# A change to a kernel

A Trainium2 kernel in raw Bass. Each change is traced through the code before it is run; then its result is given, and at the end why.

## The inputs

From the reference program:

~~~python
D_MODEL = 1024
BATCH = 1
SEQ = 512
DEPTH = 2
N_EVEN = (DEPTH + 1) // 2
N_ODD = DEPTH // 2
ALPHA = (2 * DEPTH) ** 0.25
BETA = (8 * DEPTH) ** -0.25
LN_EPS = 1e-5
MLSTM_HEADS = 4
RET_HEADS = 4
HEAD_DIM = D_MODEL // 8
MLSTM_W = MLSTM_HEADS * HEAD_DIM
RET_W = RET_HEADS * HEAD_DIM
CHUNK = 128
CONV_WIDTH = 4
IN0_SPLITS = (MLSTM_W, 2 * MLSTM_W, 3 * MLSTM_W, 4 * MLSTM_W,
              4 * MLSTM_W + MLSTM_HEADS, 4 * MLSTM_W + 2 * MLSTM_HEADS,
              4 * MLSTM_W + 2 * MLSTM_HEADS + RET_W,
              4 * MLSTM_W + 2 * MLSTM_HEADS + 2 * RET_W,
              4 * MLSTM_W + 2 * MLSTM_HEADS + 3 * RET_W)
IN0_COLS = 4 * MLSTM_W + 2 * MLSTM_HEADS + 4 * RET_W
DIL_HEADS = 8
DIL_DH = D_MODEL // 16
DIL_W = DIL_HEADS * DIL_DH
DIL_CONFIGS = ((128, 1), (512, 4), (2048, 16))
IN1_COLS = len(DIL_CONFIGS) * 3 * DIL_W
N_EXPERTS = 32
N_GROUPS = 4
EXPERTS_PER_GROUP = N_EXPERTS // N_GROUPS
TOP_K = 2
D_EXPERT = D_MODEL // 4
MOE_BLOCK = 128
def setup_inputs(seed: int = 0) -> dict:
    key = jax.random.key(seed)
    ks = jax.random.split(key, 18)
    f32 = jnp.float32
    def nrm(k, shape, scale):
        return jax.random.normal(k, shape, f32) * scale
    return {
        "x": nrm(ks[0], (BATCH, SEQ, D_MODEL), 1.0),
        "w_in_even": nrm(ks[1], (N_EVEN, D_MODEL, IN0_COLS), D_MODEL ** -0.5),
        "i_bias": nrm(ks[2], (N_EVEN, MLSTM_HEADS), 0.1),
        "f_bias": jnp.linspace(3.0, 6.0, MLSTM_HEADS)[None] + nrm(ks[3], (N_EVEN, MLSTM_HEADS), 0.1),
        "conv_w": nrm(ks[4], (N_EVEN, CONV_WIDTH, 2 * MLSTM_W), CONV_WIDTH ** -0.5),
        "conv_b": nrm(ks[5], (N_EVEN, 2 * MLSTM_W), 0.02),
        "mlstm_norm_g": 1.0 + nrm(ks[6], (N_EVEN, MLSTM_W), 0.02),
        "ret_norm_g": 1.0 + nrm(ks[7], (N_EVEN, RET_W), 0.02),
        "w_out_even": nrm(ks[8], (N_EVEN, MLSTM_W + RET_W, D_MODEL), (MLSTM_W + RET_W) ** -0.5 * BETA),
        "w_in_odd": nrm(ks[9], (N_ODD, D_MODEL, IN1_COLS), D_MODEL ** -0.5),
        "w_out_odd": nrm(ks[10], (N_ODD, DIL_W, D_MODEL), DIL_W ** -0.5 * BETA),
        "router_w": nrm(ks[11], (D_MODEL, N_EXPERTS), D_MODEL ** -0.5),
        "router_bias": nrm(ks[12], (N_EXPERTS,), 0.01),
        "w_gate": nrm(ks[13], (DEPTH, N_EXPERTS, D_MODEL, D_EXPERT), D_MODEL ** -0.5),
        "w_up": nrm(ks[14], (DEPTH, N_EXPERTS, D_MODEL, D_EXPERT), D_MODEL ** -0.5),
        "w_down": nrm(ks[15], (DEPTH, N_EXPERTS, D_EXPERT, D_MODEL), D_EXPERT ** -0.5 * BETA),
        "ln_g": 1.0 + nrm(ks[16], (DEPTH, 2, D_MODEL), 0.02),
        "ln_b": nrm(ks[17], (DEPTH, 2, D_MODEL), 0.02),
    }
def setup_inputs(seed=0):
    import zlib
    import numpy as np
    out = dict(_drawn_inputs(seed))
    spreads = {}
    factors = {'i_bias': 200.0, 'conv_b': 3.12, 'ret_norm_g': 3.468}
    for name, (base, spread) in spreads.items():
        noise = np.random.default_rng([zlib.crc32(name.encode()), seed]).standard_normal(out[name].shape)
        drawn = base * np.exp(spread * noise) if base else spread * noise
        out[name] = __import__('jax').numpy.asarray(drawn.astype(out[name].dtype))
    for name, factor in factors.items():
        out[name] = (out[name] * factor).astype(out[name].dtype)
    return out
~~~

## The kernel

This version passes the check below. Parts that the changes do not touch are left out, as marked.

~~~python
import concourse.bass as bass
from concourse import mybir
from contextlib import ExitStack, contextmanager
class Count:
    def __init__(self, eng, name="count"):
        self.eng, self.reg = eng, eng.alloc_register(name)
    def wait(self, sem, value, met):
        self.eng.reg_mov(self.reg, value)
        value = self.eng.snap(self.reg)
        self.eng.wait_ge(met, 1)
        self.eng.wait_ge(sem, value)
class Order:
    def __init__(self, eng, sem, count=None):
        self.eng, self.sem, self.n, self.loop = eng, sem, 0, None
        self.count = count or Count(eng)
    def __call__(self, ins, plain=False):
        self.n += 1
        ins.then_inc(self.sem, 1)
        value = self.n if self.loop is None else self.loop + self.n
        if plain:
            self.count.wait(self.sem, value, self.sem)
        else:
            self.eng.wait_ge(self.sem, value)
    @contextmanager
    def rolled(self, i, per_iter, iters):
        start = self.n
        self.loop, self.n = i * per_iter + start, 0
        yield
        assert self.n == per_iter, f"{self.n} links per iteration, not {per_iter}"
        self.loop, self.n = None, start + per_iter * iters
def trunk(nc, x, w_in_even, i_bias, f_bias, conv_w, conv_b, mlstm_norm_g, ret_norm_g, w_out_even,
# ... lines 32 to 34 left out
    ALU, ACT, AX = mybir.AluOpType, mybir.ActivationFunctionType, mybir.AxisListType
    ds = bass.ds
    P = 128
    T, D = x.shape[1], x.shape[2]
    NT, KT = T // P, D // P
    HD = D // 8
    NH = 4
    VW = HD + 1
    DH = D // 16
    E, EG = w_gate.shape[1], 8
    F = w_gate.shape[3]
    B = 64
    NBLK = 48
    NPAIR = NBLK // 2
    NCOL = NPAIR + 4
    EMPTY = 4096
    ALPHA = 4.0 ** 0.25
    EPS = 1e-5
    BIG = 1e30
    C = 512
    SCALE = HD ** -0.5
    OFF = (0, 512, 896, 1152)
    IN_QR = 4 * NH * HD + 2 * NH
    GATE0 = 4 * NH * HD
    LOG_GAMMA = [-0.03174869831458027, -0.01574835696813892, -0.007843177461025893, -0.003913899321136329]
    SLOPES = [2.0 ** -(h + 1) for h in range(8)]
    ctx = ExitStack()
    with ctx:
        KB = 1024
        BASE = 20 * KB
        class Zone:
            def __init__(self, start, size):
                self.at, self.end = start, start + size
            def take(self, name, shape, dt):
                n = 1
                for s in shape[1:]:
                    n *= s
                n *= 2 if dt == bf16 else 4
                t = nc.alloc_sbuf_tensor_at(name, shape, dt, offset=self.at)
                self.at += (n + 31) // 32 * 32
                assert self.at <= self.end, name
                return t
        const = Zone(BASE, 18 * KB)
        ident = const.take("ident", [P, P], f32)
        dist = const.take("dist", [P, T], f32)
        mask = const.take("mask", [P, P], f32)
        near = const.take("near", [P, 2, 256], f32)
        before = const.take("before", [P, P], bf16)
# ... lines 83 to 103 left out
        XZ = BASE + 34 * KB
# ... lines 105 to 123 left out
        R = BASE + 66 * KB
# ... lines 125 to 212 left out
        bank = [ctx.enter_context(nc.psum_tensor(f"bank{i}", [P, 512], f32)) for i in range(8)]
        y_rows = [nc.dram_tensor(f"y_rows{i}", [2 * T, D], f32).ap() for i in range(2)]
        SR = 8 * DH + 16
        far = nc.dram_tensor("far_rows", [T, SR], f32).ap()
        def sem(name):
            return ctx.enter_context(nc.semaphore(name))
        x_in, gate_in, cw_in, gb_in, gn_in, rw_in = (sem(s) for s in
            ("x_in", "gate_in", "cw_in", "gb_in", "gn_in", "rw_in"))
# ... lines 221 to 238 left out
        mbd_ready, o_read, yn_ready, y_done = (sem(s) for s in
            ("masked_m_ready", "heads_out_read", "head_normed", "y_done"))
        ln_nmr, ln_norm, ln_scaled = (sem(s) for s in ("ln_coeffs", "ln_normed", "ln_scaled"))
        ln_out = [sem("ln_out_even_tiles"), sem("ln_out_odd_tiles")]
        hi_ready, lo_ready = sem("h_hi_ready"), sem("h_lo_ready")
# ... lines 244 to 272 left out
        def unit_src(w, row0, col):
            return w[row0:row0 + 4 * P, col].rearrange("(k p) c -> p k c", p=P)
        def perm(ap):
            return ap.rearrange("p (j a) -> p a j", a=4)
        def wait_ln(eng, n, t):
            eng.wait_ge(ln_out[t % 2], 2 * n + t // 2 + 1)
        def mlstm_out(par, t):
            return bank[6 + par][:, t * VW:(t + 1) * VW] if t < 3 else bank[3 * par + 2][:, 256:256 + VW]
        block = ctx.enter_context(nc.Block())
        @block.sync
        def _(sp):
            sp.dma_start(h[:, :, :], x[0].rearrange("(t p) d -> p t d", p=P)).then_inc(x_in, 16)
            def load_unit(u, slot, w, row0, col):
                sp.wait_ge(w_lo, u + 1)
                sp.dma_start(raw[slot][:, :, :], unit_src(w, row0, col)).then_inc(raw_in[slot], 16)
            def load_ln(n):
                for t in (2, 3) if n else ():
                    wait_ln(sp, n - 1, t)
                for i, w in enumerate((ln_g, ln_b)):
                    sp.dma_start(lngb[:, i, :], w[n // 2, n % 2:n % 2 + 1, :].to_broadcast([P, D]))\
                      .then_inc(ln_in, 16)
            def load_gate_up(l, par, experts, done):
                for b, e in enumerate(experts):
                    for i, w in enumerate((w_gate, w_up)):
                        sp.dma_start(wgu[:, par, b, i, :, :].rearrange("p k f -> p (k f)"),
                                     w[l][ds(e, 1)].rearrange("a (p k) f -> p (a k f)", p=P)).then_inc(done, 16)
            def load_down(l, par, experts, done):
                for b, e in enumerate(experts):
                    sp.dma_start(wd[:, par, b, :, :].rearrange("p k n -> p (k n)"),
                                 w_down[l][ds(e, 1)].rearrange("a (p k) n -> p (a k n)", p=P)).then_inc(done, 16)
            def early_down(l):
                for par in range(2):
                    load_down(l, par, (2 * par, 2 * par + 1), wd_in[l][par])
            def early_gate_up(l):
                for par in range(2):
                    load_gate_up(l, par, (2 * par, 2 * par + 1), wgu_in[l][par])
# ... lines 309 to 312 left out
                def block_experts(j):
                    return [sp.value_load(be[0:1, ds(j + b, 1)], min_val=0, max_val=E - 1) for b in range(2)]
# ... lines 315 to 332 left out
            def load_y(l):
                sp.wait_ge(moe_done[l], 1)
                for t in range(NT):
                    sp.dma_start(y2[t][:, :], y_rows[l][2 * t * P:2 * (t + 1) * P, :]
                                 .rearrange("(p c) d -> p (c d)", c=2)).then_inc(y2_in[t], 16)
# ... lines 338 to 388 left out
        def _(pool):
            link = Order(pool, pool_o)
            column_reg = pool.alloc_register("column")
            def column(value):
                pool.reg_mov(column_reg, value)
                return pool.snap(column_reg, min_val=0, max_val=NCOL - 1)
            pool.memset(wif_hi[:, :, :].bitcast(f32), 0.0)
            pool.memset(wif_lo[:, :, :].bitcast(f32), 0.0).then_inc(gate_zero, 1)
            for t in (ident, mask):
                pool.memset(t[:, :], 0.0)
            pool.memset(before[:, :], 1.0)
# ... lines 400 to 408 left out
            for i in range(8):
                pool.memset(nslope[:, i:i + 1], -SLOPES[i])
                pool.memset(thr[:, i:i + 1], float(B * i))
            exact = dict(allow_small_or_imprecise_dtypes=True)
            pool.iota(dist[:, :], pattern=[[1, T]], base=0, channel_multiplier=-1, **exact)
            pool.iota(row128[:, :], pattern=[[1, P]], base=0, channel_multiplier=0, **exact)
            link(pool.iota(dst_of[:, :, :], pattern=[[1, 2], [2 * P, NT]], base=-EMPTY,
                           channel_multiplier=2, **exact))
            pool.affine_select(out=ident[:, :], in_=ident[:, :], compare_op=ALU.not_equal, fill=1.0,
                               base=0, pattern=[[-1, P]], channel_multiplier=1)
            pool.affine_select(out=mask[:, :], in_=mask[:, :], compare_op=ALU.is_ge, fill=BIG,
# ... lines 420 to 422 left out
            pool.affine_select(out=sel4[:, :, :], in_=sel4[:, :, :], compare_op=ALU.not_equal, fill=1.0,
                               base=0, pattern=[[-1, NH], [0, P]], channel_multiplier=1)
            pool.affine_select(out=dist[:, :], in_=dist[:, :], compare_op=ALU.is_ge, fill=BIG,
                               base=0, pattern=[[1, T]], channel_multiplier=-1)
            link(pool.iota(near[:, 0, :], pattern=[[-1, 256]], base=P, channel_multiplier=1, **exact))
# ... lines 428 to 446 left out
                def tap(m, n):
                    return cw[:, ds(i, 1), m:m + 1].rearrange("p a b -> p (a b)").to_broadcast([P, n])
# ... lines 449 to 460 left out
            def masked_m(pair):
                for par in range(2):
                    n = 2 * pair + par
                    if pair == 3:
                        pool.wait_ge(d_ready, n - 1)
                    pool.tensor_tensor(
                        mbd[par][:, :, :], mb[:, n - NH, :].rearrange("p (j t) -> p j t", t=P),
                        mask[:, None, :].to_broadcast([P, NT, P]), ALU.add).then_inc(mbd_ready, 1)
            def head_gain(pair):
                for par in range(2):
                    n = 2 * pair + par
                    pool.wait_ge(yn_ready, n + 1)
                    hd, branch = n % NH, 1 - n // NH
                    dst = og[:, branch, :, hd * HD:(hd + 1) * HD]
                    other = dst if branch else gn[:, 0:1, hd * HD:(hd + 1) * HD].to_broadcast([P, NT, HD])
                    pool.tensor_tensor(dst, hm[par][:, :, :], other, ALU.mult).then_inc(y_done, 1)
            pool.wait_ge(mb_sb, 2)
# ... lines 478 to 483 left out
            def ln_shift(n):
                pool.wait_ge(ln_in, 32 * (n + 1))
                for t in (0, 2):
                    pool.wait_ge(ln_scaled, 2 * n + t // 2 + 1)
                    pool.tensor_tensor(h[:, t, :], h[:, t, :], lngb[:, 1, :], ALU.add).then_inc(ln_out[0], 1)
            def dispatch(l):
                def scatter(par, rows_of):
                    pool.indirect_dma_start(
                        out=y_rows[l], out_offset=bass.IndirectOffsetOnAxis(ap=sidx[par][:, 0:1], axis=0),
                        in_=rows_of, in_offset=None,
                        bounds_check=2 * T - 1, oob_is_err=False).then_inc(y_out[l][par], 16)
# ... lines 495 to 507 left out
                with pool.Fori(0, iters) as it, moved.rolled(it, 2, 0):
                    for par in range(2):
# ... lines 510 to 512 left out
                        link.count.wait(y_out[l][par], 16 * it + 16, consts)
                        moved(pool.tensor_copy(sidx[par][:, :], td[:, ds(col, 1)]), plain=True)
                        scatter(par, yt[par][:, :])
                for par in range(2):
# ... lines 517 to 524 left out
            def stage_q(hp, par, first=False):
                rr = slice(64 * par, 64 * par + 64)
                ins = None if first else pool.tensor_copy(qz[par][rr, :, :], q3[rr, :, ds(hp, 1), :].rearrange("p g a t -> p (g a) t"))
                if not first:
                    ins.then_inc(qz_ready, 1)
                if isinstance(hp, int):
                    pool.wait_ge(qz_ready, 2 * hp + par + 1)
                else:
                    link.count.wait(qz_ready, 2 * hp + (par + 1), consts)
                pool.tensor_tensor(bh[par][:, :, :], near[:, :, :],
                                   nslope[:, None, ds(2 * hp + par, 1)].to_broadcast([P, 2, 256]), ALU.mult)\
                    .then_inc(bh_ready, 1)
            stage_q(0, 0, first=True)
            pool.wait_ge(bh_ready, 1)
            stage_q(0, 1)
# ... lines 540 to 554 left out
        def _(act):
# ... lines 556 to 570 left out
            def split_xt(base, tiles):
                for k in tiles:
                    act.wait_ge(xt_ps, base + k + 1)
                    act.activation(xt_hi[:, k, :], bank[k][:, :], ACT.Copy).then_inc(xt_h, 1)
            def split_unit(u, slot):
                act.wait_ge(raw_in[slot], u * 8 + (16 - 8 * slot) if not isinstance(u, int)
                            else 16 * (u // 2 + 1))
                act.wait_ge(unit_done, u + 1)
                act.activation(wh[slot][:, :, :], raw[slot][:, :, :], ACT.Copy).then_inc(w_hi, 1)
            def evacuate(c, dsts, scale=1.0):
                act.wait_ge(unit_done, 2 * c + 4)
                for dst, src in dsts:
                    ins = act.activation(dst, src, ACT.Copy, scale=scale)
                ins.then_inc(ev_a, 1)
# ... lines 585 to 594 left out
            with act.Fori(0, 2) as j:
                for i in range(4):
# ... lines 597 to 601 left out
                    elif i == 2:
                        dsts = [(v[:, ds(j, 1), b, :, 0:HD].rearrange("p a h e -> p (a h) e"),
                                 bank[st + b][:, :].rearrange("p (h e) -> p h e", e=HD)) for b in range(2)]
                    else:
                        dsts = [(og[:, ds(j, 1), b, :].rearrange("p a t -> p (a t)"), bank[st + b][:, :])
                                for b in range(2)]
# ... lines 608 to 617 left out
            def stage_k(pair):
                for par in range(2):
                    n = 2 * pair + par
                    if pair:
                        act.wait_ge(s_ready, n - 1)
                    act.activation(ks[par][:, :], qk[:, 1 - n // NH, 1, n % NH, :], ACT.Copy, scale=SCALE)\
                       .then_inc(ks_ready, 1)
            def decays(pair):
                for par in range(2):
# ... lines 627 to 629 left out
                    if n < NH:
                        act.activation(dd[par][:, 0:T], dist[:, :], ACT.Exp, scale=lgam[:, n:n + 1])\
                           .then_inc(d_ready, 1)
                        continue
# ... lines 634 to 660 left out
            def ln_normalise(n):
                act.wait_ge(ln_nmr, n + 1)
                for t in range(NT):
                    act.activation(h[:, t, :], h[:, t, :], ACT.Identity, scale=rstd[:, t:t + 1],
                                   bias=nmr[:, t:t + 1]).then_inc(ln_norm, 1)
# ... lines 666 to 679 left out
            def experts(l):
                def keep_rows(n, half):
                    act.wait_ge(xg_tr[l], 2 * n + (half + 1))
                    act.activation(xgt[:, 4 * half:4 * half + 2, :], bank[0][:, :].rearrange("p (k t) -> p k t", k=2),
                                   ACT.Copy).then_inc(xgt_a[l], 1)
                def silu(q, par):
                    act.wait_ge(gu_done[l], q + (par + 3))
                    act.wait_ge(hh_ready[l], q + (par + 1))
                    act.activation(sg[par][:, :], bank[2 + par][:, 0:F], ACT.Silu).then_inc(sg_ready[l], 1)
                def hidden_t(q, par):
                    act.wait_ge(ht_tr[l], q + (par + 3))
                    act.wait_ge(dn_done[l], q + (par + 1))
                    act.activation(htt[par][:, :, :], bank[4][:, 0:2 * P].rearrange("p (k t) -> p k t", t=P),
                                   ACT.Copy).then_inc(ht_sb[l], 1)
                def y_gated(q, par, it):
                    act.wait_ge(dn_done[l], q + (par + 3))
                    act.wait_ge(y_out[l][par], 16 * it + 16)
                    act.activation(yt[par][:, 0:512], bank[5][:, :], ACT.Copy,
                                   scale=gt[:, ds(q + par, 1)]).then_inc(ya_ready[l], 1)
                for half in range(2):
                    keep_rows(0, half)
                act.wait_ge(tb_ready, l + 1)
                iters = act.value_load(ni[0:1, 1:2], min_val=1, max_val=NBLK // 4)
                with act.Fori(0, iters) as it:
                    q = 2 * it
                    silu(q, 0)
                    silu(q, 1)
                    for par in range(2):
                        keep_rows(it + 1, par)
                        hidden_t(q, par)
                        y_gated(q, par, it)
# ... lines 711 to 717 left out
            def odd_evac(c, st, dst, src_of, scale=1.0):
                evacuate(c, [(dst(b), src_of(bank[st + b][:, :])) for b in range(2)], scale)
            def q_scale(i):
                return 1.0 if i else DH ** -0.5
            for i, t in enumerate((q3, k3)):
                split_unit(U_ODD + 2 * i + 2, 0)
# ... lines 724 to 736 left out
            def exps(hp, k):
                lay = k % 2
                act.wait_ge(nm_ready, 4 * hp + (k + 1))
                for t in range(NT):
                    cols = slice(P, 256) if (lay == 0 and t == 0) else slice(0, 256)
                    ins = act.activation(sc[lay][:, t, cols], sc[lay][:, t, cols], ACT.Exp,
                                         bias=nm[lay][:, t:t + 1],
                                         accum_out=dn[:, lay, t, ds(2 * hp + k // 2, 1)])
                ins.then_inc(p_ready, 1)
            def keep_weights(hp, k):
                lay = k % 2
                act.wait_ge(t_ready, 4 * hp + (k + 1))
                act.wait_ge(o2_ready, 4 * hp + (k + 1))
                lo = P if lay == 0 else 0
                act.activation(ptt[lay][:, 0:2, :].rearrange("p a c -> p (a c)")[:, lo:512],
                               bank[4][:, lo:512], ACT.Copy).then_inc(pta, 1)
            def pair_steps(hp, last):
                for k in range(4):
                    if not (last and k == 3):
                        exps(hp, k + 1)
                    keep_weights(hp, k)
            exps(0, 0)
            with act.Fori(0, 3) as hp:
                pair_steps(hp, False)
            pair_steps(3, True)
            act.wait_ge(mx_ready, 1)
            link(act.activation(w1[:, :, :], w1[:, :, :], ACT.Exp))
# ... lines 764 to 770 left out
        def _(dve):
# ... lines 772 to 778 left out
            def split_xt(base, tiles):
                for k in tiles:
                    dve.wait_ge(xt_h, base + k + 1)
                    dve.tensor_tensor(xt_lo[:, k, :], bank[k][:, :], xt_hi[:, k, :], ALU.subtract)\
                       .then_inc(xt_l, 1)
            def split_unit(u, slot):
                dve.wait_ge(w_hi, u + 1)
                dve.tensor_tensor(wl[slot][:, :, :], raw[slot][:, :, :], wh[slot][:, :, :], ALU.subtract)\
                   .then_inc(w_lo, 1)
            def evacuate(c, dsts, scale=None):
                dve.wait_ge(unit_done, 2 * c + 4)
                for dst, src in dsts:
                    ins = (dve.tensor_scalar(dst, src, scale, None, ALU.mult) if scale
                           else dve.tensor_copy(dst, src))
                ins.then_inc(ev_d, 1)
            def rsqrt(var, n):
                y, w, s = rstd[:, 0:n], nwt[:, 0:n], nmr[:, 0:n]
                link(dve.tensor_scalar(s, var, EPS, None, ALU.add))
                link(dve.tensor_scalar(y.bitcast(i32), s.bitcast(i32), -0.5, 1597463007.0, ALU.mult, ALU.add))
                for _ in range(3):
                    link(dve.scalar_tensor_tensor(w, y, -0.5, y, ALU.mult, ALU.mult))
                    link(dve.tensor_tensor(w, w, s, ALU.mult))
                    link(dve.scalar_tensor_tensor(y, w, 1.5, y, ALU.add, ALU.mult))
# ... lines 802 to 835 left out
            with dve.Fori(0, 2) as j:
                for i in range(4):
# ... lines 838 to 842 left out
                    elif i == 2:
                        dsts = [(v[:, ds(j, 1), b, :, 0:HD].rearrange("p a h e -> p (a h) e"),
                                 bank[st + b][:, :].rearrange("p (h e) -> p h e", e=HD)) for b in (2, 3)]
                    else:
                        dsts = [(og[:, ds(j, 1), b, :].rearrange("p a t -> p (a t)"), bank[st + b][:, :])
                                for b in (2, 3)]
# ... lines 849 to 856 left out
            def weigh(pair):
                for par in range(2):
# ... lines 859 to 867 left out
                    for kb in range(NT):
                        w = T - P * kb
                        o = 0 if n < NH else OFF[kb]
                        ins = dve.tensor_tensor(pt[pair % 2][par][:, OFF[kb]:OFF[kb] + w], src[kb], dd[par][:, o:o + w],
                                                ALU.mult)
                    ins.then_inc(pt_ready, 1)
            def pair_stats(src_of):
                for c in range(8):
                    ins = dve.bn_stats(stat[:, c, :], src_of(c // NT, c % NT))
                link(ins)
                for c in range(8):
                    ins = dve.bn_aggr(mv[:, c, :], stat[:, c, :])
                link(ins)
                rsqrt(mv[:, :, 1], 8)
            def pair_normalise(pair, src_of):
                for par in range(2):
                    if pair:
                        dve.wait_ge(y_done, 2 * pair + par - 1)
                    for t in range(NT):
                        c = NT * par + t
                        ins = dve.tensor_scalar(hm[par][:, t, :], src_of(par, t), mv[:, c, 0:1], rstd[:, c:c + 1],
                                                ALU.subtract, ALU.mult)
                    ins.then_inc(yn_ready, 1)
                dve.wait_ge(yn_ready, 2 * pair + 2)
            def finish_retention(pair):
                def out_of(par, t):
                    return bank[6 + par][:, t * HD:(t + 1) * HD]
                dve.wait_ge(o_ready, 2 * pair + 2)
                pair_stats(out_of)
                pair_normalise(pair, out_of)
                dve.tensor_copy(nwt[:, 0:1], rstd[:, 0:1]).then_inc(o_read, 1)
# ... lines 899 to 933 left out
            def tile_stats(t, s):
                return dve.bn_stats(stat[:, 2 * t + s, :], h[:, t, s * C:(s + 1) * C])
            def residual(chunk, units, st, half):
                dve.wait_ge(unit_done, units + 2)
                for t in range(NT):
                    hs = h[:, t, half * C:(half + 1) * C]
                    ins = dve.scalar_tensor_tensor(hs, hs, ALPHA, bank[st + t][:, :], ALU.mult, ALU.add)
                ins.then_inc(ev_d, 1)
                dve.wait_ge(ev_d, chunk + 1 + 2)
                for t in range(NT):
                    ins = tile_stats(t, half)
                link(ins)
            def layer_norm(n):
# ... lines 947 to 950 left out
                dve.scalar_tensor_tensor(nmr[:, 0:NT], mv[:, 0:NT, 0], -1.0, rstd[:, 0:NT], ALU.mult, ALU.mult)\
                   .then_inc(ln_nmr, 1)
                dve.wait_ge(ln_in, 32 * (n + 1))
                for t in range(NT):
                    dve.wait_ge(ln_norm, 4 * n + t + 1)
                    ins = dve.tensor_tensor(h[:, t, :], h[:, t, :], lngb[:, 0, :], ALU.mult)
                    if t % 2 == 0:
                        ins.then_inc(ln_scaled, 1)
                    else:
                        link(ins)
                        dve.tensor_tensor(h[:, t, :], h[:, t, :], lngb[:, 1, :], ALU.add).then_inc(ln_out[1], 1)
# ... lines 962 to 1050 left out
            def experts(l, made):
                def keep_rows(n, half):
                    dve.wait_ge(xg_tr[l], 2 * n + (half + 1))
                    dve.tensor_copy(xgt[:, 4 * half + 2:4 * half + 4, :],
                                    bank[1][:, :].rearrange("p (k t) -> p k t", k=2)).then_inc(xgt_d[l], 1)
                def hidden(q, par):
                    dve.wait_ge(sg_ready[l], q + (par + 1))
                    dve.wait_ge(ht_tr[l], q + (par + 1))
                    dve.tensor_tensor(hh[par][:, :], sg[par][:, :], bank[2 + par][:, F:2 * F], ALU.mult)\
                       .then_inc(hh_ready[l], 1)
                def y_gated(q, par, it):
                    dve.wait_ge(dn_done[l], q + (par + 3))
                    dve.wait_ge(y_out[l][par], 16 * it + 16)
                    dve.tensor_scalar(yt[par][:, 512:D], bank[6][:, :], gt[:, ds(q + par, 1)], None, ALU.mult)\
                       .then_inc(yd_ready[l], 1)
                for half in range(2):
                    keep_rows(0, half)
                dve.wait_ge(tb_ps, l + 1)
                tb = bank[6]
                dve.tensor_scalar(td[:, :], tb[:, 0:NCOL], float(EMPTY), None, ALU.add)
                dve.tensor_copy(gt[:, :], tb[:, NCOL:2 * NCOL]).then_inc(tb_ready, 1)
                picks(l, made, 2)
                iters = dve.value_load(ni[0:1, 1:2], min_val=1, max_val=NBLK // 4)
                with dve.Fori(0, iters) as it, made.rolled(it, 4, 0):
                    q = 2 * it
                    hidden(q, 0)
                    hidden(q, 1)
                    keep_rows(it + 1, 0)
                    y_gated(q, 0, it)
                    keep_rows(it + 1, 1)
                    picks(l, made, q + 4)
                    y_gated(q, 1, it)
            def add_experts(l):
                for t in range(NT):
                    dve.wait_ge(y2_in[t], 16 * (l + 1))
                    link(dve.scalar_tensor_tensor(h[:, t, :], h[:, t, :], ALPHA, y2[t][:, 0:D], ALU.mult, ALU.add))
                    link(dve.tensor_tensor(h[:, t, :], h[:, t, :], y2[t][:, D:2 * D], ALU.add))
                    for s in range(2):
                        ins = tile_stats(t, s)
                link(ins)
            split_xt(8, range(KT))
            split_unit(U_WOUT + 2, 0)
            split_unit(U_WOUT + 3, 1)
            residual(8, U_WOUT + 2, 0, 0)
            residual(9, U_WOUT + 4, 4, 1)
            layer_norm(0)
            made = Order(dve, pick_o[0], link.count)
            route(0, made)
            experts(0, made)
            add_experts(0)
            layer_norm(1)
            for u in range(2):
                split_xt(16, range(4 * u, 4 * u + 4))
                split_unit(U_ODD + u, u)
            def odd_evac(c, st, dst, src_of, scale=None):
                evacuate(c, [(dst(b), src_of(bank[st + b][:, :])) for b in (2, 3)], scale)
            def q_scale(i):
                return None if i else DH ** -0.5
            for i, t in enumerate((q3, k3)):
                split_unit(U_ODD + 2 * i + 2, 0)
                odd_evac(10 + i, 4 * i, lambda b: t[:, 0, b, :], lambda s: s, q_scale(i))
                split_unit(U_ODD + 2 * i + 3, 1)
            with dve.Fori(1, 3) as g:
                for i, t in enumerate((q3, k3)):
                    split_unit(4 * g + (U_ODD + 2 * i + 2), 0)
                    odd_evac(2 * g + (10 + i), 4 * i,
                             lambda b: t[:, ds(g, 1), b, :].rearrange("p g (a j) -> p (g a) j", a=4),
                             perm, q_scale(i))
                    split_unit(4 * g + (U_ODD + 2 * i + 3), 1)
            for g in range(3):
                split_unit(U_ODDV + 2 * g + 2, 0)
                odd_evac(16 + g, 4 * (g % 2), lambda b: v3[:, g, b, :], lambda s: s)
                split_unit(U_ODDV + 2 * g + 3, 1)
            dve.wait_ge(unit_done, U_WOUT2 + 2)
            dve.memset(qz[0][64:P, :, :], 0.0)
            dve.memset(qz[1][0:64, :, :], 0.0)
            dve.wait_ge(ev_d, 19 + 2)
            dve.wait_ge(ev_a, 17 + 2)
            dve.tensor_copy(qz[0][0:64, :, :], q3[0:64, :, 0, :]).then_inc(qz_ready, 1)
            def biased(hp, k):
                lay, hd = k % 2, 2 * hp + k // 2
                if lay == 0:
                    dve.wait_ge(bh_ready, hd + 1)
                if isinstance(hp, int):
                    dve.wait_ge(s2_ready, 4 * hp + k + 3)
                else:
                    link.count.wait(s2_ready, 4 * hp + (k + 3), consts)
                for t in range(NT):
                    c = slice(P, 256) if (lay == 0 and t == 0) else slice(0, 256)
                    bk = bank[2 * lay + t // 2][:, 256 * (t % 2):256 * (t % 2) + 256]
                    ins = dve.tensor_tensor_reduce(out=sc[lay][:, t, c], in0=bk[:, c], in1=bh[k // 2 % 2][:, lay, c],
                                                   scale=1.0, scalar=-3.0e38, op0=ALU.add, op1=ALU.max,
                                                   accum_out=mm[lay][:, t:t + 1])
                link(ins)
                dve.tensor_scalar(nm[lay][:, :], mm[lay][:, :], -1.0, None, ALU.mult).then_inc(nm_ready, 1)
                dve.tensor_copy(ms[:, lay, :, ds(hd, 1)].rearrange("p t a -> p (t a)"), mm[lay][:, :])\
                   .then_inc(sb_ready, 1)
            def keep_weights(hp, k):
                dve.wait_ge(t_ready, 4 * hp + (k + 1))
                dve.wait_ge(o2_ready, 4 * hp + (k + 1))
                dve.tensor_copy(ptt[k % 2][:, 2:4, :].rearrange("p a c -> p (a c)"), bank[5][:, :])\
                   .then_inc(ptd, 1)
            def keep_out(hp, k):
                par, lay = k // 2, k % 2
                dve.wait_ge(o2_ready, 4 * hp + (k + 3))
                dve.wait_ge(qz_ready, 2 * hp + 2)
                dve.tensor_copy(
                    q3[:, lay, ds(hp, 1), :].rearrange("p g (t u c) -> p (g t) u c", t=NT, u=2)[:, :, par, :],
                    bank[6 + lay][:, 0:NT * DH].rearrange("p (t c) -> p t c", c=DH)).then_inc(oe_ready, 1)
            def pair_steps(hp, last):
                for k in range(4):
                    if not (last and k == 3):
                        biased(hp, k + 1)
                    keep_weights(hp, k)
                    if k:
                        keep_out(hp, k - 1)
                keep_out(hp, 3)
            biased(0, 0)
            with dve.Fori(0, 3) as hp, link.rolled(hp, 4, 3):
                pair_steps(hp, False)
            pair_steps(3, True)
            dve.wait_ge(far_in, 32)
            m1, d1, m2, d2 = ms[:, 0, :, :], dn[:, 0, :, :], me[:, :, 0:8], me[:, :, 8:16]
            dve.wait_ge(p_ready, 16)
            link(dve.tensor_tensor(mx[:, :, :], m1, m2, ALU.max))
            link(dve.tensor_tensor(w1[:, :, :], m1, mx[:, :, :], ALU.subtract))
            dve.tensor_tensor(w2[:, :, :], m2, mx[:, :, :], ALU.subtract).then_inc(mx_ready, 1)
            dve.wait_ge(we_ready, 1)
            link(dve.tensor_tensor(dsum[:, :, :], w1[:, :, :], d1, ALU.mult))
            link(dve.tensor_tensor(mx[:, :, :], w2[:, :, :], d2, ALU.mult))
            link(dve.tensor_tensor(dsum[:, :, :], dsum[:, :, :], mx[:, :, :], ALU.add))
            link(dve.reciprocal(dsum[:, :, :], dsum[:, :, :]))
            link(dve.tensor_tensor(w1[:, :, :], w1[:, :, :], dsum[:, :, :], ALU.mult))
            dve.tensor_tensor(w2[:, :, :], w2[:, :, :], dsum[:, :, :], ALU.mult).then_inc(wn_ready, 1)
            def near_out(hp):
                return q3[:, 0, hp, :].rearrange("p (t u c) -> p t u c", t=NT, u=2)
            for hp in range(4):
                ins = dve.tensor_tensor(near_out(hp), near_out(hp),
                                        w1[:, :, 2 * hp:2 * hp + 2, None].to_broadcast([P, NT, 2, DH]), ALU.mult)
            link(ins)
            for hp in range(4):
                dve.wait_ge(far_scaled, hp + 1)
                o2 = q3[:, 2, :, 2 * DH * hp:2 * DH * (hp + 1)].rearrange("p t (u c) -> p t u c", u=2)
                dve.tensor_tensor(near_out(hp), near_out(hp), o2, ALU.add).then_inc(yo_ready, 1)
            split_xt(24, range(4))
            residual(19, U_WOUT2 + 1, 4, 0)
            residual(20, U_WOUT2 + 2, 0, 1)
            layer_norm(2)
            made = Order(dve, pick_o[1], link.count)
            route(1, made)
            experts(1, made)
            add_experts(1)
            layer_norm(3)
        @block.tensor
        def _(pe):
            pe.sem_inc(unit_done, 2)
            pe.sem_inc(s2_ready, 2)
            pe.sem_inc(o2_ready, 2)
            for l in range(2):
                pe.sem_inc(gu_done[l], 2)
                pe.sem_inc(dn_done[l], 2)
                pe.sem_inc(ht_tr[l], 2)
            def transpose_tiles(nk, src):
                for k in range(nk):
                    for t in range(NT):
                        ins = pe.transpose(bank[k][:, t * P:(t + 1) * P], src(k, t), ident[:, :])
                    ins.then_inc(xt_ps, 1)
            def unit(u, slot, half, out_of, x_cols=None, nk=8, xt_from=None):
                pe.wait_ge(w_lo, u + 3)
                if xt_from is not None:
                    pe.wait_ge(xt_l, xt_from + min(4 * (half + 1), nk))
                for i in range(4):
                    for kk in range(4):
                        k = 4 * half + kk
                        for n, (xp, wp) in enumerate(((xt_hi, wh), (xt_hi, wl), (xt_lo, wh))):
                            if x_cols is None:
                                a, b = wp[slot][:, kk, i * P:(i + 1) * P], xp[:, k, :]
                            else:
                                a, b = x_cols(xp, k, i), wp[slot][:, kk, :]
                            ins = pe.matmul(out_of(i), a, b, start=(k == 0 and n == 0),
                                            stop=(k == nk - 1 and n == 2))
                ins.then_inc(unit_done, 1)
            def in_order(xp, k, i):
                return xp[:, k, i * P:(i + 1) * P]
            def by_residue(xp, k, i):
                return perm(xp[:, k, :])[:, i, :]
            def chunk(c, a, u, st, x_cols=None, xt_from=None):
                pe.wait_ge(ev_d, c + 1)
                if a is not None:
                    pe.wait_ge(ev_a, a + 1)
                for half in range(2):
                    unit(u + half, half, half, lambda i: bank[st + i][:, :], x_cols, xt_from=xt_from)
            pe.wait_ge(consts, 1)
            pe.wait_ge(x_in, 16)
            transpose_tiles(KT, lambda k, t: h[:, t, k * P:(k + 1) * P])
            pe.wait_ge(cw_in, 32)
            pe.wait_ge(xt_l, KT)
            for k in range(8):
                ins = pe.transpose(bank[6][:, 5 * k:5 * k + 5], cwr[0:5, k * P:(k + 1) * P], ident[0:5, 0:5])
            ins.then_inc(cw_ps, 1)
            pe.wait_ge(gate_lo, 1)
            for k in range(KT):
                for n, (xp, wp) in enumerate(((xt_hi, wif_hi), (xt_hi, wif_lo), (xt_lo, wif_hi))):
                    ins = pe.matmul(bank[7][:, :], wp[:, k, :], xp[:, k, :], start=(k == 0 and n == 0),
                                    stop=(k == KT - 1 and n == 2))
            ins.then_inc(gate_tr, 1)
            with pe.Fori(0, 2) as j:
                chunk(4 * j, 4 * j, 8 * j, 0)
                pe.wait_ge(rows_ready, 1)
                pe.wait_ge(cw_sb, 1)
                chunk(4 * j + 1, 4 * j + 1, 8 * j + 2, 4)
                chunk(4 * j + 2, 4 * j + 2, 8 * j + 4, 0, in_order)
                chunk(4 * j + 3, 4 * j + 3, 8 * j + 6, 4, in_order)
            pe.wait_ge(ev_a, 7 + 2)
            pe.wait_ge(ev_d, 7 + 2)
            for i in range(NH):
                ins = pe.matmul(bank[i][:, :], sel4[0:4, i, :], mrow[0:4, :], start=True, stop=True)
            ins.then_inc(mb_ps, 1)
            pe.wait_ge(ev_a, 8 + 2)
            pe.wait_ge(ev_d, 8 + 2)
            for t in range(NT):
                ins = pe.transpose(bank[4][:, 64 * t:64 * t + 64], rows[:, t * P:(t + 1) * P], ident[0:64, 0:64])
            ins.then_inc(uc_ps, 1)
            pe.wait_ge(mb_sb, 2)
            pe.wait_ge(uc_sb, 1)
            def scores(pair):
                for par in range(2):
                    n = 2 * pair + par
                    pe.wait_ge(ks_ready, n + 1)
                    if pair:
                        pe.wait_ge(pt_ready, n - 1)
                    b = 3 * par
                    dst = (bank[b][:, :], bank[b + 1][:, 0:384], bank[b + 2][:, 0:256], bank[b + 1][:, 384:512])
                    for kb in range(NT):
                        ins = pe.matmul(dst[kb], ks[par][:, kb * P:(kb + 1) * P],
                                        qk[:, 1 - n // NH, 0, n % NH, kb * P:T], start=True, stop=True)
                    ins.then_inc(s_ready, 1)
            def mix(pair):
                for par in range(2):
                    n = 2 * pair + par
                    pe.wait_ge(pt_ready, n + 1)
                    if pair:
                        pe.wait_ge(o_read, pair)
                    for t in range(NT):
                        if n < NH:
                            dst, width = bank[6 + par][:, t * HD:(t + 1) * HD], HD
                        else:
                            dst, width = mlstm_out(par, t), VW
                        for kb in range(t + 1):
                            c = OFF[kb] + (t - kb) * P
                            ins = pe.matmul(dst, pt[pair % 2][par][:, c:c + P], v[:, 1 - n // NH, kb, n % NH, 0:width],
                                            start=(kb == 0), stop=(kb == t))
                    ins.then_inc(o_ready, 1)
            scores(0)
            for pair in range(4):
                if pair < 3:
                    scores(pair + 1)
                mix(pair)
            pe.wait_ge(y_done, 8)
            pe.wait_ge(o_read, 4)
            transpose_tiles(KT, lambda k, t: og[:, k // 4, t, (k % 4) * HD:(k % 4 + 1) * HD])
            chunk(8, None, U_WOUT, 0, in_order, xt_from=KT)
            chunk(9, None, U_WOUT + 2, 4, in_order)
            def router(l):
                pe.wait_ge(rw_in, 32)
                def logits(t):
                    pe.wait_ge(rt_sb, NT * l + t + 1)
                    for k in range(KT):
                        ins = pe.matmul(bank[4][:, t * E:(t + 1) * E], ht[:, k, t * P:(t + 1) * P], rw[:, k, :],
                                        start=(k == 0), stop=(k == KT - 1))
                    return ins
                for t in range(NT):
                    wait_ln(pe, 2 * l, t)
                    if t >= 2:
                        pe.wait_ge(rt_sb, NT * l + t - 1)
                    for k in range(KT):
                        ins = pe.transpose(bank[2 * (t % 2) + k // 4][:, (k % 4) * P:(k % 4 + 1) * P],
                                           h[:, t, k * P:(k + 1) * P], ident[:, :])
                    ins.then_inc(rt_ps, 1)
                    if t:
                        logits(t - 1)
                logits(NT - 1).then_inc(lg_ps, 1)
                pe.wait_ge(oh_ready, l + 1)
                for t in range(NT):
                    for s in range(t + 1):
                        ins = pe.matmul(bank[5][:, t * E:(t + 1) * E], (before if s == t else ones_bf)[:, :],
                                        ohs[:, s, :], start=(s == 0), stop=(s == t))
                for s in range(NT):
                    ins = pe.matmul(bank[5][:, P:P + E], ones_bf[:, :], ohs[:, s, :],
                                    start=(s == 0), stop=(s == NT - 1))
                ins.then_inc(cnt_ps, 1)
            def experts(l):
                pe.wait_ge(lo_ready, NT * (l + 1))
                def rows(n, half):
                    pe.wait_ge(pick_ready[l], n + 1)
                    if not (isinstance(n, int) and half == 0):
                        pe.wait_ge(xgt_a[l], 2 * n + half)
                        pe.wait_ge(xgt_d[l], 2 * n + half)
                    for k in range(4):
                        for t in range(NT):
                            for i, part in enumerate((h_hi, h_lo)):
                                ins = pe.matmul(bank[k // 2][:, (k % 2) * 2 * P:(k % 2 + 1) * 2 * P],
                                                part[:, t, 4 * half + k:D:KT], pick[:, t, :],
                                                start=(t == 0 and i == 0), stop=(t == NT - 1 and i == 1))
                    ins.then_inc(xg_tr[l], 1)
                def gate_up(q, par, it):
                    pe.wait_ge(xgt_a[l], q + 2)
                    pe.wait_ge(xgt_d[l], q + 2)
                    pe.wait_ge(hh_ready[l], q + (par + 1))
                    pe.wait_ge(wgu_in[l][par], 64 * it + 64)
                    for k in range(KT):
                        for b in range(2):
                            ins = pe.matmul(bank[2 + par][B * b:B * (b + 1), :], xgt[:, k, P * par + B * b:P * par + B * (b + 1)],
                                            wgu[:, par, b, :, k, :], start=(k == 0), stop=(k == KT - 1))
                    ins.then_inc(gu_done[l], 1)
                def down(q, par, it):
                    pe.wait_ge(hh_ready[l], q + (par + 3))
                    for k in range(2):
                        ins = pe.transpose(bank[4][:, k * P:(k + 1) * P], hh[par][:, k:F:2], ident[:, :])
                    ins.then_inc(ht_tr[l], 1)
                    pe.wait_ge(tb_ready, l + 1)
                    pe.wait_ge(ht_sb[l], q + (par + 1))
                    pe.wait_ge(wd_in[l][par], 32 * it + 32)
                    pe.wait_ge(ya_ready[l], q + (par + 1))
                    pe.wait_ge(yd_ready[l], q + (par + 1))
                    for n in range(2):
                        for k in range(2):
                            for b in range(2):
                                ins = pe.matmul(bank[5 + n][B * b:B * (b + 1), :], htt[par][:, k, B * b:B * (b + 1)],
                                                wd[:, par, b, k, n * 512:(n + 1) * 512],
                                                start=(k == 0), stop=(k == 1))
                    ins.then_inc(dn_done[l], 1)
                for half in range(2):
                    rows(0, half)
                pe.wait_ge(ab_ready, l + 1)
                for c in range(8):
                    ins = pe.matmul(bank[6][:, 0:2 * NCOL], aoh[:, c, :], bv[:, c, :],
                                    start=(c == 0), stop=(c == 7))
                ins.then_inc(tb_ps, 1)
                pe.wait_ge(blk_ready, l + 1)
                iters = pe.value_load(ni[0:1, 1:2], min_val=1, max_val=NBLK // 4)
                pe.wait_ge(first_right, l + 1)
                with pe.Fori(0, iters) as it:
                    q = 2 * it
                    gate_up(q, 0, it)
                    gate_up(q, 1, it)
                    for par in range(2):
                        rows(it + 1, par)
                        down(q, par, it)
            router(0)
            experts(0)
            for t in (2, 3):
                wait_ln(pe, 1, t)
            pe.wait_ge(moe_done[0], 1)
            transpose_tiles(KT, lambda k, t: h[:, t, k * P:(k + 1) * P])
            for i in range(2):
                chunk(10 + i, 8 + i, U_ODD + 2 * i, 4 * i, xt_from=2 * KT)
            with pe.Fori(1, 3) as g:
                for i in range(2):
                    chunk(2 * g + (10 + i), 2 * g + (8 + i), 4 * g + (U_ODD + 2 * i), 4 * i)
            for g in range(3):
                chunk(16 + g, 14 + g, U_ODDV + 2 * g, 4 * (g % 2), by_residue if g else in_order)
            pe.wait_ge(ev_a, 17 + 2)
            pe.wait_ge(ev_d, 19 + 2)
            def pair_tile(hp, g, cols):
                return k3[:, g, ds(hp, 1), cols].rearrange("p a t -> p (a t)")
            def odd_scores(hp, k):
                par, lay, pair = k // 2 % 2, k % 2, hp + k // 4
                pe.wait_ge(qz_ready, 2 * hp + (k // 2 + 1))
                for t in range(NT):
                    blk = slice(t * P, (t + 1) * P)
                    bk = bank[2 * lay + t // 2][:, 256 * (t % 2):256 * (t % 2) + 256]
                    if lay == 0 and t == 0:
                        ins = pe.matmul(bk[:, P:256], qz[par][:, 0, blk], pair_tile(pair, 0, blk),
                                        start=True, stop=True)
                    elif lay == 0:
                        ins = pe.matmul(bk, qz[par][:, 0, blk], pair_tile(pair, 0, slice((t - 1) * P, (t + 1) * P)),
                                        start=True, stop=True)
                    else:
                        for g in (1, 2):
                            ins = pe.matmul(bk[:, (g - 1) * P:g * P], qz[par][:, g, blk],
                                            pair_tile(pair, g, blk), start=True, stop=True)
                ins.then_inc(s2_ready, 1)
            def weights_t(hp, k):
                lay = k % 2
                pe.wait_ge(p_ready, 4 * hp + (k + 1))
                for t in range(NT):
                    for c in range(2):
                        if lay == 0 and t == 0 and c == 0:
                            continue
                        ins = pe.transpose(bank[4 + t // 2][:, 256 * (t % 2) + c * P:256 * (t % 2) + (c + 1) * P],
                                           sc[lay][:, t, c * P:(c + 1) * P], ident[:, :])
                ins.then_inc(t_ready, 1)
            def odd_mix(hp, k):
                par, lay = k // 2, k % 2
                pe.wait_ge(pta, 4 * hp + (k + 1))
                pe.wait_ge(ptd, 4 * hp + (k + 1))
                pe.wait_ge(oe_ready, 4 * hp + (k + 1))
                hv = lambda g, t: v3[:, g, t, ds((2 * hp + par) * DH, DH)]
                for t in range(NT):
                    o = bank[6 + lay][:, t * DH:(t + 1) * DH]
                    w = lambda c: ptt[lay][:, t, c * P:(c + 1) * P]
                    if lay == 0 and t == 0:
                        ins = pe.matmul(o, w(1), hv(0, 0), start=True, stop=True)
                    else:
                        g = (0, 0) if lay == 0 else (1, 2)
                        s = (t - 1, t) if lay == 0 else (t, t)
                        pe.matmul(o, w(0), hv(g[0], s[0]), start=True, stop=False)
                        ins = pe.matmul(o, w(1), hv(g[1], s[1]), start=False, stop=True)
                ins.then_inc(o2_ready, 1)
            def pair_steps(hp, last):
                for k in range(4):
                    weights_t(hp, k)
                    if not (last and k >= 2):
                        odd_scores(hp, k + 2)
                    odd_mix(hp, k)
            odd_scores(0, 0)
            odd_scores(0, 1)
            with pe.Fori(0, 3) as hp:
                pair_steps(hp, False)
            pair_steps(3, True)
            for hp in range(4):
                pe.wait_ge(yo_ready, hp + 1)
                for t in range(NT):
                    ins = pe.transpose(bank[hp][:, t * P:(t + 1) * P], q3[:, 0, hp, t * P:(t + 1) * P], ident[:, :])
                ins.then_inc(xt_ps, 1)
            pe.wait_ge(xt_l, 3 * KT + 4)
            for c in range(2):
                unit(U_WOUT2 + c, c, 0, lambda i: bank[4 * (1 - c) + i][:, :], in_order, nk=4)
            router(1)
            experts(1)
_INS = ["x", "w_in_even", "i_bias", "f_bias", "conv_w", "conv_b", "mlstm_norm_g", "ret_norm_g", "w_out_even",
        "w_in_odd", "w_out_odd", "router_w", "router_bias", "w_gate", "w_up", "w_down", "ln_g", "ln_b"]
def kernel(**inputs):
    import numpy as _np
    import concourse.bacc as _bacc
    from concourse import mybir as _mybir
    from concourse.bass_utils import run_bass_kernel_spmd as _run
    nc = _bacc.Bacc("TRN2", target_bir_lowering=False, num_devices=1)
    arrays, args = {}, []
    for name in _INS:
        a = _np.ascontiguousarray(inputs[name])
        arrays[f"in_{name}"] = a
        args.append(nc.dram_tensor(f"in_{name}", a.shape, _mybir.dt.from_np(a.dtype), kind="ExternalInput").ap())
    o = nc.dram_tensor("out", inputs["x"].shape, _mybir.dt.float32, kind="ExternalOutput").ap()
    trunk(nc, *args, o)
    r = _run(nc, [arrays], core_ids=[0])
    return r.results[0]["out"]
~~~

## The check

Each version is built for the chip and then run in the instruction-level simulator with its race detector on. The run must end, and the outputs must be finite and agree with the reference within bounds. A version can fail by a data race, a semaphore race, a deadlock, NaN or inf, wrong values, a read of memory that it has not written, or a refusal by the build. The simulator fills memory that was never written with NaN and refuses most reads of bytes that still belong to an earlier tile.

## Change 1, to the kernel above

~~~diff
--- before.py
+++ after.py
@@ -1210,6 +1210,9 @@
                 pe.sem_inc(gu_done[l], 2)
                 pe.sem_inc(dn_done[l], 2)
                 pe.sem_inc(ht_tr[l], 2)
+            def keep_warm(n, b=7):
+                for _ in range(n):
+                    pe.matmul(bank[b][:, :], ident[:, :], dist[:, :], start=True, stop=True)
             def transpose_tiles(nk, src):
                 for k in range(nk):
                     for t in range(NT):
@@ -1319,6 +1322,7 @@
                         ins = pe.matmul(bank[4][:, t * E:(t + 1) * E], ht[:, k, t * P:(t + 1) * P], rw[:, k, :],
                                         start=(k == 0), stop=(k == KT - 1))
                     return ins
+                keep_warm(10, 7 if l else 3)
                 for t in range(NT):
                     wait_ln(pe, 2 * l, t)
                     if t >= 2:
@@ -1330,6 +1334,7 @@
                     if t:
                         logits(t - 1)
                 logits(NT - 1).then_inc(lg_ps, 1)
+                keep_warm(9)
                 pe.wait_ge(oh_ready, l + 1)
                 for t in range(NT):
                     for s in range(t + 1):
@@ -1340,6 +1345,7 @@
                                     start=(s == 0), stop=(s == NT - 1))
                 ins.then_inc(cnt_ps, 1)
             def experts(l):
+                keep_warm(6)
                 pe.wait_ge(lo_ready, NT * (l + 1))
                 def rows(n, half):
                     pe.wait_ge(pick_ready[l], n + 1)
@@ -1402,6 +1408,8 @@
             for t in (2, 3):
                 wait_ln(pe, 1, t)
             pe.wait_ge(moe_done[0], 1)
+            pe.wait_ge(ln_nmr, 2)
+            keep_warm(0)
             transpose_tiles(KT, lambda k, t: h[:, t, k * P:(k + 1) * P])
             for i in range(2):
                 chunk(10 + i, 8 + i, U_ODD + 2 * i, 4 * i, xt_from=2 * KT)
~~~

### Trace

1. Hunks in order.
   - `keep_warm(n, b=7)` is a new helper: n fp32 matmuls of `ident` [128,128] by `dist` [128,512] into all of `bank[b]`, with no semaphore wait or increment.
   - `router(l)`: ten of them, into bank 3 for l=0 and bank 7 for l=1, before the `wait_ln` loop.
   - `router(l)`: nine into bank 7 after the `logits(NT - 1)` increment.
   - `experts(l)`: six into bank 7 at the start.
   - Before the second `transpose_tiles`: `pe.wait_ge(ln_nmr, 2)` and `keep_warm(0)`, which emits nothing.

2. Operands. Is the matmul legal and are its inputs written? The stationary operand is fp32 SBUF with 128 columns, the moving operand has 512 columns, and the output is 512 fp32, exactly one 2 KiB bank. `ident` and `dist` come from the `const` zone and are filled by pool. PE executes `pe.wait_ge(consts, 1)` at its start, and ACT already uses `dist` in `decays`. The printed code shows no later write of either. `start=True` clears only the target bank's bits, and each product is complete in itself. This closes as far as the printed lines go.

3. First call, l=0, bank 3. Who used bank 3 last? `chunk(8, None, U_WOUT, 0, ...)` writes banks 0–3, and DVE `residual(8, U_WOUT + 2, 0, 0)` reads `bank[st + t]` for t=0..3, so bank 3 is read by its fourth instruction. Its completion is announced by `ins.then_inc(ev_d, 1)`, followed by `dve.wait_ge(ev_d, chunk + 1 + 2)`, that is 11. Evacuation of chunk c therefore brings ev_d to c+3.

4. Does PE see ev_d at 11 before the warm matmuls? `chunk(9, ...)` runs `pe.wait_ge(ev_d, c + 1)`, value 10, which chunk 7's evacuation meets. Its units wait on `w_lo` for U_WOUT+5 and U_WOUT+6; those increments come from `split_unit(U_WOUT + 2, 0)` and `split_unit(U_WOUT + 3, 1)`, both before `residual(8)` in DVE order. The `xt_l` wait in chunk 8 is earlier too. None of these covers the read. Only `pe.wait_ge(rw_in, 32)` then remains, and its DMA issue lies in left-out lines. The first ordering on DVE's residual visible in the router is `wait_ln(pe, 2 * l, t)`, after the warm matmuls.

5. Does l=1 avoid the dependence on the unseen DMA? `router(1)` waits on the same `rw_in` value 32, already met in `router(0)`, so it adds nothing. Before it, `unit(U_WOUT2 + c, c, 0, ...)` writes banks 4–7 for c=0 and banks 0–3 for c=1. DVE `residual(19, U_WOUT2 + 1, 4, 0)` reads banks 4–7, bank 7 last, after `unit_done` U_WOUT2+3, so after c=0.
   The warm matmuls target bank 7. PE's waits on the way are `xt_l` 3*KT+4 = 28, met by `split_xt(24, range(4))`, which precedes `residual(19)`; and `w_lo` U_WOUT2+3 and U_WOUT2+4 for the two units. Those weight splits also precede the residual: no `split_unit` is printed between the attention phase and `residual(19)`, and the residual follows `split_xt(24, range(4))` directly. `unit` itself has no ev_d wait, while `chunk` has one.

6. Could engine order close it? The PE write and the DVE read are on different engines. The Trainium skill's architecture page says engines run in parallel and meet only through semaphores. Its PSUM page adds that a TensorE write and a VectorE read of one bank and quadrant at once collide, and that the hardware does not stall. The 48 matmuls of unit c=1 probably give DVE time to finish bank 7, but that is timing, not an order. The finding stands: a write after an unordered read, in bank 7 for l=1, and in bank 3 for l=0 unless the unseen `rw` load waits on the residual.

7. Remaining calls. `keep_warm(9)` into bank 7 follows `wait_ln` for all four tiles. Those `ln_out` increments come after both residuals in DVE's chain, so their bank 7 reads are over. `keep_warm(6)` follows `oh_ready` and the bank 5 matmuls, and no printed reader of bank 7 appears there; `route` and `picks` are unseen. `keep_warm(0)` is empty.

8. The new wait: can `ln_nmr` reach 2? `layer_norm(1)` increments it before `ln_norm` and `ln_out`. PE has just passed `wait_ln(pe, 1, t)` for t=2,3, which come after that increment. There is no deadlock.

9. Weighing. Values should stay right in the likely timing, since the warm results are never used. The race detector, however, should meet the warm matmuls writing a bank that DVE's residual still has an unordered read on. Bank 7 in `router(1)` rests wholly on printed lines, and bank 3 in `router(0)` would come earlier. The forecast is a data race; the remaining doubt is whether the detector accepts the wide timing margin.

Verdict before the run: it fails with a data race (chance of passing: 22 in 100).

### Result

The version failed with a data race.

~~~text
PsumBankConflict: PSUM bank conflict (core 0): PE WRITE(bank3) and the earlier DVE READ(bank3) both use PSUM bank 3, partitions 0-31, and nothing orders them: the earlier instruction is DVE instruction #281 and engine PE is only synchronized with DVE instructions through #277.
Prior Instruction I-2716 : DVE TensorScalarPtr out=[dt.float32@h_74_set+3072:[[4096, 128], [1, 512]]] in=[dt.float32@h_74_set+3072:[[4096, 128], [1, 512]], 1.4142135623730951, dt.float32@bank3_set:[[512, 128], [1, 512]]] op0=AluOpType.mult reverse0=False op1=AluOpType.add reverse1=False apply_transpose=False is_tensor_scalar_addr=False is_scalar_tensor_tensor=True is_tensor_tensor_scan=False negate_second_output=False  update:S[evacuated_dve]++1
Current Instruction I-4857 :  PE Matmult wait:S[rw_in]>=32 out=[dt.float32@bank3_set:[[512, 128], [1, 512]]] in=[dt.float32@dist_50_set:[[512, 128], [1, 512]], dt.float32@ident_49_set:[[128, 128], [1, 128]]] start_tensor_calc=True stop_tensor_calc=True tile_size=(128, 128) tile_position=(0, 0) 
~~~

## Trying a fix

Steps 4 and 5 found it: PE's bank 3 write waiting `rw_in`>=32 is `keep_warm(10, 7 if l else 3)`; DVE #281 is `residual(8)`'s last read, beyond #277. The repair needs `ev_d` waits of 11, and 22 for bank 7 in `router(1)`.

~~~diff
--- before.py
+++ after.py
@@ -1323,4 +1323,5 @@
                                         start=(k == 0), stop=(k == KT - 1))
                     return ins
+                pe.wait_ge(ev_d, 19 + 3 if l else 8 + 3)
                 keep_warm(10, 7 if l else 3)
                 for t in range(NT):
~~~

`residual(8)` raises `ev_d` to 11 on its bank 3 read, and `residual(19)` raises it to 22 on its bank 7 read. PE has already issued the units both need, so no deadlock follows. DVE waits for each count before its next increment, so the semaphore stays ordered. The remaining doubt is a hidden reader of bank 7 in the left-out lines of `route`, beside `keep_warm(9)` or `keep_warm(6)`, or a reuse of `dist`'s bytes. Chance of passing: 87 in 100.

The patched version passed the check.

The pass bears out the missing `ev_d` order; the patched version was not run on a chip. The wait cures the fault and keeps all 25 warm matmuls of each layer, 50 in all. It gives up the overlap of the ten with the first half's residual; they may still run beside the second half's. The count 22 was not tested alone, since no run had reported bank 7. The doubts about left-out readers were guesses, and the check met no such fault.

## Why change 1 failed

The rule comes from the message and the Trainium skill's PSUM page: two engines that use one bank and quadrant need an order between them, or they can collide. Before the change, `wait_ln(pe, 2 * l, t)` stood ahead of the router's first bank writes and ordered them after the residual.

On a chip nothing forces the order, but chunk 9's 96 matmuls, 48 of them after the last split, make an overlap unlikely (not run).

The trace in hindsight. The forecast before the run was right. Steps 3, 4 and 5 hold and decided it; the recount agrees: 11 after `residual(8)`, 28 for `xt_l`, 48 matmuls per unit.

Step 1 miscounts: the new wait stands before the third call of `transpose_tiles`, since the second is the one on `og` before chunk 8; nothing rested on it.

The failing run settles step 4's open doubt: the wait on `rw_in` leaves PE without the residual's order, so the unseen `rw` load orders nothing here. Step 5's bank 7 case was not reported, because the run stopped at bank 3; by the printed lines it was an unordered pair too, and the patched version orders it with 22. Step 7's clearance of bank 7 in `route` and `picks` rests on left-out lines; the patched version keeps both calls, `keep_warm(9)` and `keep_warm(6)`, and passed.

To carry over. When filler matmuls are added ahead of a wait, name the last read or write of the target bank on each other engine and check that a wait already passed asks for a value that cannot be reached without an increment at or ordered after that access; a lower value of the same semaphore, as with `ev_d` here, or increments from earlier instructions of that engine do not count.
